# A change to a kernel

A Trainium2 kernel in raw Bass. Each change is traced through the code before it is run; then its result is given, and at the end why.

## The inputs

From the reference program:

~~~python
D_MODEL = 1024
BATCH = 1
SEQ = 256
DEPTH = 2
D_MIX = D_MODEL
SSD_INNER = D_MODEL // 2
SSD_HEAD_DIM = 64
SSD_HEADS = SSD_INNER // SSD_HEAD_DIM
SSD_GROUPS = 2
SSD_HEADS_PER_GROUP = SSD_HEADS // SSD_GROUPS
SSD_STATE = 64
SSD_CONV = 4
SSD_CHUNK = 128
SSD_CONV_DIM = SSD_INNER + 2 * SSD_GROUPS * SSD_STATE
DT_MIN = 0.001
DT_MAX = 0.1
MLA_HEADS = 4
MLA_Q_RANK = D_MODEL // 4
MLA_KV_RANK = D_MODEL // 8
MLA_NOPE = 64
MLA_ROPE = 32
MLA_V = 64
MLA_OUT = MLA_HEADS * MLA_V
MLA_SCALE = (MLA_NOPE + MLA_ROPE) ** -0.5
MLA_Q_BLOCK = 128
ROPE_THETA = 10000.0
GM_GROUPS = 4
GM_GROUP_DIM = 64
GM_WIDTH = GM_GROUPS * GM_GROUP_DIM
GM_CHUNK = 128
IN_SIZES = (SSD_INNER, SSD_INNER, SSD_GROUPS * SSD_STATE, SSD_GROUPS * SSD_STATE, SSD_HEADS,
            MLA_Q_RANK, MLA_KV_RANK, MLA_ROPE, GM_WIDTH, GM_WIDTH)
D_IN = sum(IN_SIZES)
D_FF = 2816
N_EXPERTS = 8
TOP_K = 2
DN_ALPHA = (2 * DEPTH) ** 0.25
DN_BETA = (8 * DEPTH) ** -0.25
LN_EPS = 1e-5
RMS_EPS = 1e-6
def setup_inputs(seed=0):
    out = dict(first_inputs(seed))
    for name, value in second_inputs(seed + 1).items():
        if name != "x":
            out[name + "_2"] = value
    return out
def setup_inputs(seed=0):
    import zlib
    import numpy as np
    out = dict(_drawn_inputs(seed))
    spreads = {}
    factors = {'ssd_conv_b': 3.813,
     'ssd_d': 4.956,
     'ssd_norm_w': 4.964,
     'mla_q_norm': 8.0,
     'mla_kv_norm': 8.0,
     'gm_ln_g': 8.0,
     'gm_ln_b': 8.0,
     'b_mod_2': 3.017,
     'norm_mix_2': 8.0,
     'moba_q_norm_2': 8.0,
     'moba_k_norm_2': 8.0,
     'moba_out_norm_2': 8.0,
     'diff_q_norm_2': 8.0,
     'diff_k_norm_2': 8.0,
     'diff_lambda_2': 4.617,
     'diff_subln_2': 8.0,
     'norm_ffn_2': 7.094}
    for name, (base, spread) in spreads.items():
        noise = np.random.default_rng([zlib.crc32(name.encode()), seed]).standard_normal(out[name].shape)
        drawn = base * np.exp(spread * noise) if base else spread * noise
        out[name] = __import__('jax').numpy.asarray(drawn.astype(out[name].dtype))
    for name, factor in factors.items():
        out[name] = (out[name] * factor).astype(out[name].dtype)
    return out
~~~

## The kernel

This version passes the check below. Parts that the changes do not touch are left out, as marked.

~~~python
from contextlib import ExitStack, nullcontext
import concourse.bass as bass
from concourse import mybir
F32 = mybir.dt.float32
I32 = mybir.dt.int32
F32R = mybir.dt.float32r
ALU = mybir.AluOpType
ACT = mybir.ActivationFunctionType
AXX = mybir.AxisListType.X
ALPHA = (2 * 2) ** 0.25
LAM_INIT = [0.2, 0.35550906759096926]
MLA_SCALE = 96 ** -0.5
NEG = -1e30
NS = 6
NH = 3
# ... lines 16 to 27 left out
    def last(self):
        return self.sem, self.n
class Counting:
    def wait_ge(self, sem, value):
        return self
    def then_inc(self, sem, by):
        return self
# ... lines 35 to 53 left out
        before, self.held[b] = self.held[b], key
# ... lines 55 to 58 left out
def hybrid_kernel(nc, a, out):
    ctx = ExitStack()
    with ctx:
        def sb(name, shape, dt=F32):
            return ctx.enter_context(nc.sbuf_tensor(name, shape, dt))
        def over(name, shape, offset):
            return nc.alloc_sbuf_tensor_at(name, shape, F32R, offset=offset)
        def sb_over(name, shape, name_r):
            at_ = (nc.sbuf_base + 31) // 32 * 32
            t = sb(name, shape)
            return t, over(name_r, shape, at_)
        when = {}
        def signal(name, by=1):
            return Signal(ctx.enter_context(nc.semaphore("s_" + name)), when, by)
# ... lines 73 to 79 stand in the diff
        PT, PTr = sb_over("PT", [128, 4304], "PTr")
        YK = sb("YK", [128, 2, 1024])
        at_qk = (nc.sbuf_base + 31) // 32 * 32
        QK = sb("QK", [128, 4, 4, 256])
# ... lines 84 to 113 left out
        st = sb("st", [128, 256])
# ... lines 115 to 122 stand in the diff
        sstat = sb("sstat", [128, 96])
# ... lines 124 to 127 left out
        R = Banks(bank[4:8])
# ... lines 129 to 140 left out
        QKf = QK[:, :, :, :].rearrange("p a b c -> p (a b c)")
# ... lines 142 to 147 left out
        YTf = YT[:, :, :].rearrange("p k c -> p (k c)")
# ... lines 149 to 176 left out
        ga_F = PTr[:, 0:1024].bitcast(F32).rearrange("p (q t j s) -> p q t j s", q=2, t=2, j=2)
# ... lines 178 to 185 stand in the diff
        lgT = PT[0:8, 3584:3840]
# ... lines 187 to 194 left out
        def stat(n, *name):
            if name not in columns:
                if column[0] + n > 256:
                    column[0] = 0
                columns[name] = st[:, column[0]:column[0] + n]
                column[0] += n
            return columns[name]
# ... lines 202 to 208 left out
        def sums_at(m, j):
            if m == 2 and j < 2:
                return YTf[:, 1024 * j:1024 * j + 1024], None
            if m == 6:
                return QKf[:, 1024 * j:1024 * j + 1024], None
            order = [0, 1, 4, 3, 5, 7] if j < 2 else [0, 1, 2, 3, 4, 5, 7]
            i = order.index(m)
            return acc_of(j), (order[i - 1], j) if i else None
        plan, where = [], {}
        def block(key, *parts):
            where[key] = len(plan)
            plan.append((key, parts))
# ... lines 221 to 257 left out
        def weave(main, extra, lead=2, tail=1):
# ... lines 259 to 271 left out
        for i, n in enumerate((0, 1, 1, 1, 1, 2, 2)):
            put_blocks(first_win[1 + i:2 + i] + own[i:i + 1] + next_[:n])
# ... lines 274 to 280 stand in the diff
        put_blocks(weave(ffn_blocks(*[(("moe", x), a["moe_w1"][0, x], a["moe_w3"][0, x], a["moe_w2"][0, x]) for x in range(8)]), mods((4, 2)), 6, 6))
        IN_MOE = [(4, 2)]
        WIN2 = [6, 7, 8, 9, 0, 1, 2, 3, 10, 11, 4, 5]
        for l in range(2):
            win2 = [(("win2", l, i), (kview(8, 256), krows(a["w_in_2"][l][:, 256 * i:256 * i + 256]))) for i in WIN2]
# ... lines 286 to 290 left out
        split = [key for key, _ in plan if key[0] != "mod" and key not in WHOLE]
# ... lines 292 to 299 stand in the diff
        TOGETHER = (1, 2, 3, 5, 6, 7)
# ... lines 301 to 330 left out
        main, many, few = Signals("main"), Signals("many"), Signals("few")
        s_acc, s_pool, s_drain = signal("acc"), signal("pool"), [signal("drain_" + e) for e in ("pe", "act", "dve")]
# ... lines 333 to 340 left out
        def at(*name):
            if counting[0]:
                return main.act.sem, 0
            return when[name]
# ... lines 345 to 348 left out
        def use_of(s, key):
            return "use", "main" if key in WHOLE else used_in(s, turn_of[key]), key
# ... lines 351 to 356 stand in the diff
# ... lines 357 to 359 left out
        def group_before(key, g):
            if g:
# ... lines 362 to 371 stand in the diff
                ps, before = R.take(key)
                if before is not None:
                    pe.wait_ge(*at("free", *before))
                return ps
            def psum2(*key):
                ps, before = R2.take(key)
                if before is not None:
                    pe.wait_ge(*at("free", *before))
                return ps
# ... lines 381 to 384 left out
            def product(ps, xh, xl, wh, wl, first, last):
                pe.matmul(ps, xh, wh, start=first, stop=False)
                pe.matmul(ps, xh, wl, start=False, stop=False)
                return pe.matmul(ps, xl, wh, start=False, stop=last)
            def busy(n, *free, ps=None):
                ps = ps or Y[0][0]
                for z in free:
                    pe.wait_ge(*at(*z))
                for _ in range(n):
                    pe.matmul(ps[:, 0:128], ones, ident, start=True, stop=True)
# ... lines 395 to 436 left out
            def summed(place):
                for m, j in sums.get(place, []):
# ... lines 439 to 447 left out
                    else:
                        pe.wait_ge(*at("acc", m, j))
                        for h in range(2):
# ... lines 451 to 462 stand in the diff
                            kc = 2 * kk + i
                            x = pe.transpose(ban[kk][:, 256 * i + 128 * t:256 * i + 128 * t + 128], src[:, t, 128 * kc:128 * kc + 128], ident)
                        if t:
                            x.then_inc(*main.turn((*key, "turned", kk)))
# ... lines 467 to 484 left out
            def last_blocks(name, l, *blocks):
                for i in blocks:
                    summed(turn_of[name, l, i])
                for t in range(2):
                    for h, i in ([(h, i) for i in blocks for h in range(2)] if t == 0 else [(h, i) for h in range(2) for i in blocks]):
# ... lines 490 to 495 left out
                        if i == blocks[-1]:
                            x.then_inc(*main.prod(("Y", name, l, t, h), *([("use", "main", (name, l, i))] if t and h else [])))
# ... lines 498 to 529 stand in the diff
                wh, wl = weights(s, *key, "w2", i)
# ... lines 531 to 603 left out
            def mixer1(l, m):
                M = ("m1", l)
                fresh = [True]
                def features_ready(kc):
# ... lines 608 to 613 stand in the diff
                    wh, wl = (w[:, 0:8 * n].rearrange("p (k c) -> p k c", k=8) for w in (wh, wl))
                    ps = psum(*M, "token", c0)
                    for t in range(2):
                        z = slice(128 * t, 128 * t + 128)
                        for kc in range(8):
                            features_ready(kc)
                            x = product(ps[:, n * t:n * t + n], hh[:, kc, z], hl[:, kc, z], wh[:, kc, :], wl[:, kc, :], kc == 0, kc == 7)
                    x.then_inc(*main.prod((*M, "token", c0), ("use", "main", ("win", l, c0))))
# ... lines 622 to 732 left out
                def whole_block(i, y_free, first):
# ... lines 734 to 744 left out
                    x.then_inc(*main.prod(("use", "main", key)))
# ... lines 746 to 752 stand in the diff
# ... lines 753 to 789 left out
                last_blocks("wout", l, 0, 1)
# ... lines 791 to 796 stand in the diff
                        psum2(*M, "proj", i)
# ... lines 798 to 809 left out
                def turn_group(gi):
                    for kk in range(2):
# ... lines 812 to 814 left out
                        for j in range(4):
                            k, t = 2 * kk + j // 2, j % 2
# ... lines 817 to 823 stand in the diff
# ... lines 824 to 865 left out
                to_features((*M, "yT"), YK, [[(*M, "moba", 1)]] * 2, (1,))
# ... lines 867 to 877 stand in the diff
                for t in range(2):
                    x = pe.transpose(ps[:, 8 * t:8 * t + 8], lgT[:, 128 * t:128 * t + 128], ident[0:8, 0:8])
                x.then_inc(*main.turn(("router turned",)))
# ... lines 881 to 1008 left out
            busy(18, ps=Y[1][1])
# ... lines 1010 to 1027 stand in the diff
            pe.wait_ge(*at("flag"))
# ... lines 1029 to 1043 left out
            for l in range(2):
# ... lines 1045 to 1047 left out
                else:
                    summed((m, "start"))
# ... lines 1050 to 1062 stand in the diff
            M = ("m1", l)
# ... lines 1064 to 1083 left out
        def scalar_program(act):
# ... lines 1085 to 1099 left out
            def sd(name, ss):
                act.wait_ge(*at(*name, "var"))
                act.activation(ss, ss, ACT.Sqrt).then_inc(*main.act((*name, "sd")))
            def summed(place):
                for m, j in sums.get(place, []):
                    if j == 2:
                        for h in range(2):
                            act.wait_ge(*at("gatesum", m, h))
                            if h == 0 and m >= NG:
                                act.wait_ge(*at("r", m - NG, 1, 1))
                            ps = R2.of("gatesum", 0, h) if m == 0 else R.of("gatesum", m, h)
                            act.activation(gate[m % NG][:, 512 * h:512 * h + 512], ps[:, :], ACT.Identity, bias=(ones[:, 0:1] if m < 4 else 0.0)).then_inc(
                                *main.act(("gate", m, h), ("free", "gatesum", m, h)))
# ... lines 1113 to 1117 left out
            def together(m):
                if m in TOGETHER:
                    act.wait_ge(*at("sum", m, 1))
                    act.activation(both[:, :], R.of("together", m)[:, 0:16], ACT.Copy).then_inc(*main.act(("sums", m), ("free", "together", m)))
# ... lines 1122 to 1138 stand in the diff
                    act.wait_ge(*at("h", m, "turned", odd))
# ... lines 1140 to 1142 left out
                    for i in range(2):
# ... lines 1144 to 1152 stand in the diff
                        act.wait_ge(*at(*M, "yT", "turned", kk))
# ... lines 1154 to 1159 left out
                    else:
                        act.wait_ge(*at(*M, "yT", 2 * kk + 1))
                    act.activation(hh[:, 2 * kk:2 * kk + 2, :], YT[:, 2 * kk:2 * kk + 2, :], ACT.Copy).then_inc(*main.act((*M, "yh", kk)))
# ... lines 1163 to 1169 stand in the diff
                    for h in range(len(results_of(g))):
                        act.wait_ge(*at(s.part, *key, "up", g, "w1"))
# ... lines 1172 to 1218 left out
            def mixer1(l, m):
                M = ("m1", l)
                pc = 41 * l
                def block(c0):
                    high_halves(main, ahead(turn_of["win", l, c0]))
                    summed(turn_of["win", l, c0])
                def token_block(c0, n):
                    act.wait_ge(*at(*M, "token", c0))
                    pv = R.of(*M, "token", c0)[:, 0:2 * n].rearrange("p (t c) -> p t c", t=2)
                    if c0 < 512:
                        act.activation(zc[:, :, c0:c0 + n], pv, ACT.Copy).then_inc(*main.act((*M, "z", c0), ("free", *M, "token", c0)))
                    else:
                        act.activation(P1[:, :, c0 - 1280:c0 - 1280 + n], pv, ACT.Copy).then_inc(*main.act((*M, "p1", c0), ("free", *M, "token", c0)))
# ... lines 1232 to 1328 left out
                def states():
                    act.wait_ge(*at(*M, "state"))
                    act.activation(S0[:, :], R2.of(*M, "state")[:, 0:256], ACT.Copy).then_inc(*main.act((*M, "S0"), ("free", *M, "state")))
                def scale(kc):
                    return pA[:, pc + 30 + kc:pc + 31 + kc]
# ... lines 1334 to 1340 stand in the diff
                token_block(1536, 256)
# ... lines 1342 to 1382 left out
# ... lines 1383 to 1390 stand in the diff
                        act.wait_ge(*at(*z))
                    act.activation(dst, R2.of(*M, "proj", i)[:, :].rearrange("p (t c) -> p t c", t=2), ACT.Copy).then_inc(
# ... lines 1393 to 1575 left out
            def rows(tile, landed, r0, src):
                act.dma_start(tile[r0:r0 + src.shape[0], 0:src.shape[1]], src).then_inc(*landed)
            for i in range(5):
                g, b = (a["ln0_g"], a["ln0_b"]) if i == 0 else (a["post_ln_g"][(i - 1) // 2, (i - 1) % 2], a["post_ln_b"][(i - 1) // 2, (i - 1) % 2])
                rows(prmD, s_pd(), 16 * i, g.rearrange("(k p) -> k p", p=128))
                rows(prmD, s_pd(("pD rows",)), 16 * i + 8, b.rearrange("(k p) -> k p", p=128))
# ... lines 1582 to 1587 stand in the diff
                rows(prmB, s_pb(), b0, a["norm_mix_2"][l].rearrange("(k p) -> k p", p=128))
                rows(prmB, s_pb(), b0 + 8, a["norm_ffn_2"][l].rearrange("(k p) -> k p", p=128))
# ... lines 1590 to 1599 stand in the diff
# ... lines 1600 to 1603 left out
# ... lines 1604 to 1611 stand in the diff
# ... lines 1612 to 1647 left out
        def vector_program(dve):
# ... lines 1649 to 1651 left out
            def settled():
                dve.wait_ge(*vec.last())
# ... lines 1654 to 1710 left out
            def low_halves(s, upto):
                while done[0] <= upto:
                    i = done[0]
                    n = where[split[i]]
                    while mods_left and where[mods_left[0]] < n:
                        gemv(mods_left.pop(0))
                    z = 1344 if split[i][0] == "win" and split[i][2] == 2048 else SLOT
                    dve.wait_ge(*at("hi", home(s, i), i))
                    hi = ring_hi[i % NH][:, 0:z].bitcast(F32)
                    dve.tensor_tensor(ring_lo[n % NS][:, 0:z], ring[n % NS][:, 0:z], hi, ALU.subtract).then_inc(*s.lo(("lo", home(s, i), i)))
                    done[0] += 1
            def rstd(name, ss, n, eps):
                settled()
                dve.tensor_scalar(ss, ss, 1.0 / n, eps, ALU.mult, ALU.add).then_inc(*vec((*name, "var")))
                dve.wait_ge(*at(*name, "sd"))
                dve.reciprocal(ss, ss).then_inc(*vec())
            def statistics(i, t, h, src, ready):
                dve.wait_ge(*at(*ready))
                dve.bn_stats(stat(12, "ln bs", i, t)[:, 6 * h:6 * h + 6], src[:, t, 512 * h:512 * h + 512]).then_inc(*vec())
# ... lines 1730 to 1744 stand in the diff
                    dve.wait_ge(*at("xn", i, t))
# ... lines 1746 to 1763 stand in the diff
                    dve.wait_ge(*at("cols", m, 1))
                    ps = R.of("h", m, kk)
                    for i in range(2):
# ... lines 1767 to 1773 stand in the diff
# ... lines 1774 to 1796 left out
            def boundary(m, y_of, ready):
                for t in range(2):
                    for h in range(2):
# ... lines 1800 to 1823 stand in the diff
# ... lines 1824 to 1837 left out
                    for h in range(len(results_of(g))):
                        dve.wait_ge(*at(s.part, *key, "uh", g, h))
                        dve.tensor_tensor(ful[g % 2][:, 2 * h:2 * h + 2, :], fu[g % 2][:, 2 * h:2 * h + 2, :],
# ... lines 1841 to 1848 stand in the diff
# ... lines 1849 to 1914 left out
            def mixer1(l, m):
# ... lines 1916 to 1920 left out
                def block(name, i):
                    low_halves(main, ahead(turn_of[name, l, i]))
                    summed(turn_of[name, l, i])
# ... lines 1924 to 2076 left out
                def outputs():
# ... lines 2078 to 2084 left out
                    dve.tensor_tensor(YK[:, :, 0:512].rearrange("p t (g d) -> p t g d", g=2), xtok[:, :, :].rearrange("p t (g d) -> p t g d", g=2),
                                      bc(ss.rearrange("p (t g) -> p t g", t=2).unsqueeze(3), [128, 2, 2, 256]), ALU.mult).then_inc(*vec((*M, "ssd")))
                def late_features():
                    dve.wait_ge(*at(*M, "yT", "turned", 2))
# ... lines 2089 to 2095 stand in the diff
                latents()
# ... lines 2097 to 2134 left out
            def mixer2(l, m):
                M = ("m2", l)
                def block(name, i):
                    summed(turn_of[name, l, i])
                    low_halves(main, ahead(turn_of[name, l, i]))
# ... lines 2140 to 2183 left out
                def diff_normed():
                    ss = stat(8, *M, "diff", "ss")
                    dve.wait_ge(*at(*M, "diff", "sd"))
                    dve.reciprocal(ss, ss).then_inc(*vec())
                    settled()
                    y4 = YK[:, :, 512:1024].rearrange("p t (h d) -> p t h d", h=4)
# ... lines 2190 to 2196 stand in the diff
                block("win2", 8)
# ... lines 2198 to 2262 left out
                dve.tensor_copy(lgT, R.of("router")[0:8, 0:256]).then_inc(*vec(("router rows made",), ("free", "router")))
# ... lines 2264 to 2376 left out
                    dve.tensor_tensor(U[:, 0:c], su[:, 0:c], R.of("up", G, "w3")[:, 0:c], ALU.mult).then_inc(*s.vec(("few", "u", G), ("free", "up", G, "w3")))
# ... lines 2378 to 2434 left out
# ... lines 2435 to 2444 stand in the diff
            summed((0, "end"))
# ... lines 2446 to 2455 stand in the diff
# ... lines 2456 to 2481 left out
            for t in range(2):
# ... lines 2483 to 2500 stand in the diff
                summed((m, "end"))
# ... lines 2502 to 2511 left out
        def gpsimd_program(pool):
# ... lines 2513 to 2589 left out
            def after_mixer1(l):
                M = ("m1", l)
                pool.wait_ge(*at(*M, "yT", "turned", 1))
# ... lines 2593 to 2598 stand in the diff
# ... lines 2599 to 2620 left out
# ... lines 2621 to 2626 stand in the diff
            edges(1)
# ... lines 2628 to 2633 stand in the diff
# ... lines 2634 to 2745 left out
~~~

## The check

Each version is built for the chip and then run in the instruction-level simulator with its race detector on. The run must end, and the outputs must be finite and agree with the reference within bounds. A version can fail by a data race, a semaphore race, a deadlock, NaN or inf, wrong values, a read of memory that it has not written, or a refusal by the build. The simulator fills memory that was never written with NaN and refuses most reads of bytes that still belong to an earlier tile. The race detector takes semaphore waits and drains, with what follows from them, as order. Queue order serves between TensorE's matmuls and transposes, except in the row-tile case below; on another engine it does not order a compute instruction's write after an earlier compute instruction's read, whatever the distance. It also counts as data races, when nothing orders them, two engines on one PSUM bank and 32-partition quadrant, reads included; two matmuls from different row tiles of one tiling mode into one bank and quadrant; and two Pool instructions in which different Q7 cores both read or both write the same 16 partitions, the cores being counted from each operand's start partition. A wait on an engine's compute instruction covers its earlier compute instructions. Most reads of SBUF or PSUM bytes last written under another tensor's name are refused, padding included.

## Change 1, to the kernel above

~~~diff
--- before.py
+++ after.py
@@ -73,7 +73,7 @@
         ring, ring_lo = zip(*[sb_over(f"ring{i}", [128, SLOT], f"ring_lo{i}") for i in range(NS)])
         ring_hi = [sb(f"ring_hi{i}", [128, SLOT], F32R) for i in range(NH)]
         X = sb("X", [128, 2, 1024])
-        hT, hl = sb_over("hT", [128, 8, 256], "hl")
+        hA, hl = sb_over("hA", [128, 8, 256], "hl")
         hh = sb("hh", [128, 8, 256], F32R)
         XN, xl = sb_over("XN", [128, 2, 1024], "xl")
         YT, yl = sb_over("YT", [128, 8, 256], "yl")
@@ -115,8 +115,8 @@
         pos = sb("pos", [128, 2], I32)
         rp2 = sb("rp2", [128, 2, 2, 8])
         mlaw = sb("mlaw", [128, 1280])
-        rtr, rtl = sb_over("rtr", [128, 8, 8], "rtl")
-        rth = sb("rth", [128, 8, 8], F32R)
+        rtr = sb("rtr", [128, 8, 8])
+        eps = sb("eps", [128, 2])
         comb = sb("comb", [128, 2, 8])
         st2 = sb("st2", [128, 48])
         flag = sb("flag", [128, 1], I32)
@@ -178,8 +178,9 @@
         GT = PTr[:, 1024:1536].rearrange("p (j t) -> p j t", j=2)
         yh, ylo = PTr[:, 1536:2560], PTr[:, 2560:3584]
         U = PT[:, 3584:4096]
-        hTf, hlf = (v[:, :, :].rearrange("p k c -> p (k c)") for v in (hT, hl))
-        hg = [QKf[:, 1024 * j:1024 * j + 1024].rearrange("p (k s) -> p k s", k=8) for j in range(2)] + [hTf[:, 1024:2048].rearrange("p (k s) -> p k s", k=8)]
+        hAf, hlf = (v[:, :, :].rearrange("p k c -> p (k c)") for v in (hA, hl))
+        hT = QKf[:, 2048:4096].rearrange("p (k c) -> p k c", k=8)
+        hg = [QKf[:, 1024 * j:1024 * j + 1024].rearrange("p (k s) -> p k s", k=8) for j in range(2)] + [hAf[:, 1024:2048].rearrange("p (k s) -> p k s", k=8)]
         hgl = [hgl2[:, j] for j in range(2)] + [hlf[:, 1024:2048].rearrange("p (k s) -> p k s", k=8)]
         hgh = [hgh2[:, j] for j in range(2)] + [hlf[:, 0:1024].rearrange("p (k s) -> p k s", k=8)]
         xh = hh[:, :, :].rearrange("p (t k) c -> p t (k c)", t=2)
@@ -274,7 +275,10 @@
             next_ = next_[n:]
         put_blocks(first_win[8:] + rowblocks(("wout", 0), a["w_out"][0]))
         ON_PE = [("mod", 0, 0, 0), ("mod", 0, 1, 0)] + [("mod", 0, 2, p) for p in range(4)]
-        WHOLE = [("wout", l, i) for l in range(2) for i in (2, 3)]
+        FIRST = {("win", 0, 1280): ("win", 0, 1536), ("ffn", 0, "w1", 0, 0): ("ffn", 0, "w1", 0, 1), ("win", 1, 1280): ("win", 1, 1536),
+                 ("win2", 0, 6): ("win2", 0, 7), ("ffn2", 0, "w1", 0, 0): ("ffn2", 0, "w1", 0, 1),
+                 ("win2", 1, 6): ("win2", 1, 7), ("ffn2", 1, "w1", 0, 0): ("ffn2", 1, "w1", 0, 1)}
+        WHOLE = [("wout", l, i) for l in range(2) for i in (2, 3)] + list(FIRST)
         put_blocks(weave(ffn_blocks((("ffn", 0), a["ffn_w1"][0], a["ffn_w3"][0], a["ffn_w2"][0])),
                          mods((1, 2), (4, 0), (4, 1), (2, 0), (2, 1), (2, 2), (3, 0), (3, 1))))
         put_blocks(weave(win_blocks(1) + rowblocks(("wout", 1), a["w_out"][1]), mods((3, 2))))
@@ -292,8 +296,8 @@
         turn_of = {key: i for i, key in enumerate(split)}
         moe0, moe1 = turn_of["moe", 0, "w1", 0, 0], turn_of["moe", 7, "w2", 10]
         EARLY = 2
-        STAGE = [("win", 0, 1280), ("ffn", 0, "w1", 0, 0), ("win", 1, 1280), ("moe", 0, "w1", 0, 0),
-                 ("win2", 0, 6), ("ffn2", 0, "w1", 0, 0), ("win2", 1, 6), ("ffn2", 1, "w1", 0, 0)]
+        STAGE = [("win", 0, 1536), ("ffn", 0, "w1", 0, 1), ("win", 1, 1536), ("moe", 0, "w1", 0, 0),
+                 ("win2", 0, 7), ("ffn2", 0, "w1", 0, 1), ("win2", 1, 7), ("ffn2", 1, "w1", 0, 1)]
         END = [("wout", 0, 1), ("ffn", 0, "w2", 10), ("wout", 1, 1), ("moe", 0, "w1", 0, 0),
                ("wout2", 0, 1), ("ffn2", 0, "w2", 10), ("wout2", 1, 1), ("ffn2", 1, "w2", 10)]
         sums = {}
@@ -351,6 +355,8 @@
         def tile_of(i):
             return ring_hi[i % NH], ring_lo[where[split[i]] % NS]
         def feeds(s, key):
+            if key in FIRST:
+                return turn_of[FIRST[key]] + 1
             i = turn_of[key]
             return min(i + 2, moe1) if moe0 <= i <= moe1 else ahead(i)
         def buffers_before(key, g):
@@ -362,10 +368,12 @@
                 return key, g - 1
             return (("moe", key[1] - 1), 5) if key[0] == "moe" and key[1] else None
         def ahead(i, look=2):
-            for k in range(i + 2, i + look + 1):
-                if k >= len(split) or (split[k][0:2] != split[i][0:2] and split[k][0] in ("win", "ffn", "win2", "ffn2", "moe")):
+            for k in range(i + 1, i + look + 1):
+                if k >= len(split) or k != moe0 and (split[k][0:2] != split[i][0:2] and split[k][0] in ("win", "ffn", "win2", "ffn2", "moe")):
                     return min(k - 1, len(split) - 1)
             return min(i + look, len(split) - 1, moe0 + EARLY - 1 if i < moe0 else len(split))
+        def order_of(m):
+            return (2, 3, 0, 1) if m in (1, 5, 7) else (0, 1, 2, 3)
         def tensor_program(pe):
             R.start()
             def psum(*key):
@@ -451,12 +459,14 @@
                             ps = psum("gatesum", m, h)
                             x = pe.matmul(ps[:, :], ones, v[:, 512 * h:512 * h + 512], start=True, stop=True)
                             x.then_inc(*main.small(("gatesum", m, h), ("sum", m, j)))
-            def to_features(key, src, ready, steps=range(4)):
+            def to_features(key, src, ready, steps=range(4), second_half=None):
                 ban = {}
                 for t in range(2):
                     for name in ready[t]:
                         pe.wait_ge(*at(*name))
                     for kk in steps:
+                        if t and kk == 2 and second_half:
+                            pe.wait_ge(*at(*second_half))
                         if t == 0:
                             ban[kk] = psum(*key, kk)
                         for i in range(2):
@@ -498,32 +508,46 @@
                         elif t and h:
                             x.then_inc(*main.prod(("use", "main", (name, l, i))))
             def swiglu(s, keys, m, y_free):
-                groups = [(key, g) for key in keys for g in range(6)]
+                groups, unready = [(key, g) for key in keys for g in range(6)], [0, 1, 2, 3]
                 for G, (key, g) in enumerate(groups):
                     for n in ("w1", "w3"):
-                        up(s, key, g, n, m, G == 0 and n == "w1")
+                        up(s, key, g, n, m, unready)
                     if G:
                         before, b = groups[G - 1]
                         last = G == len(groups) - 1
                         for i in results_of(b)[:1 if last else 2]:
                             down(s, before, i, range(2), y_free[before])
                 last_down(s, key)
-            def up(s, key, g, n, m, fresh):
-                if n == "w1" and key[0] != "moe":
+            def up(s, key, g, n, m, unready):
+                if n == "w1" and key[0] != "moe" and (*key, n, g, 0) not in FIRST:
                     summed(turn_of[(*key, n, g, 0)])
                 ban = [psum(s.part, *key, "up", g, n, h) for h in range(len(results_of(g)))]
                 steps = 8 // len(halves_of(g))
                 for k in halves_of(g):
+                    if (*key, n, g, k) in FIRST:
+                        first_up((*key, n, g, k), m, ban)
+                        continue
                     wh, wl = weights(s, *key, n, g, k)
                     wh, wl = (w[:, :].rearrange("p (k c) -> p k c", k=steps) for w in (wh, wl))
                     for c in range(2 * len(ban)):
                         ps, z = ban[c // 2][:, 256 * (c % 2):256 * (c % 2) + 256], slice(128 * c, 128 * c + 128)
                         for q in range(steps):
                             kc = steps * k + q
-                            if fresh and c == 0 and kc % 2 == 0:
+                            if kc // 2 in unready:
                                 pe.wait_ge(*at("h", m, kc // 2))
+                                unready.remove(kc // 2)
                             x = product(ps, wh[:, q, z], wl[:, q, z], hh[:, kc, :], hl[:, kc, :], kc == 0 and c % 2 == 0, kc == 7 and c % 2 == 1)
                     x.then_inc(*s.prod(("use", s.part, (*key, n, g, k)), (s.part, *key, "up", g, n)))
+            def first_up(key, m, ban):
+                w = ring[where[key] % NS][:, :].rearrange("p (k c) -> p k c", k=4)
+                pe.wait_ge(*at("arrived", where[key]))
+                for c in range(4):
+                    for kc in range(4):
+                        if c == 0:
+                            pe.wait_ge(*at("hT", m, kc))
+                        x = pe.matmul(ban[c // 2][:, 256 * (c % 2):256 * (c % 2) + 256], w[:, kc, 128 * c:128 * c + 128], hT[:, kc, :],
+                                      start=kc == 0 and c % 2 == 0, stop=False)
+                x.then_inc(*main.prod(("use", "main", key)))
             def down(s, key, i, tiles, y_free):
                 if key[0] != "moe" and 0 in tiles:
                     summed(turn_of[(*key, "w2", i)])
@@ -608,6 +632,17 @@
                     if fresh[0] and kc % 2 == 0:
                         pe.wait_ge(*at("h", m, kc // 2))
                         fresh[0] = kc < 6
+                def first_block():
+                    key = "win", l, 1280
+                    w = ring[where[key] % NS][:, :].rearrange("p (k c) -> p k c", k=8)
+                    ps = psum(*M, "token", 1280)
+                    pe.wait_ge(*at("arrived", where[key]))
+                    for t in range(2):
+                        for kc in range(8):
+                            if t == 0:
+                                pe.wait_ge(*at("hT", m, kc))
+                            x = pe.matmul(ps[:, 256 * t:256 * t + 256], hT[:, kc, 128 * t:128 * t + 128], w[:, kc, :], start=kc == 0, stop=kc == 7)
+                    x.then_inc(*main.prod((*M, "token", 1280), ("use", "main", key)))
                 def token_block(c0, n):
                     summed(turn_of["win", l, c0])
                     wh, wl = weights(main, "win", l, c0)
@@ -746,7 +781,7 @@
                 def gate_block(p):
                     if l == 0:
                         first_gate(p)
-                token_block(1280, 256)
+                first_block()
                 token_block(1536, 256)
                 gate_block(0)
                 feature_block(512)
@@ -791,6 +826,17 @@
             def mixer2(l, m):
                 M = ("m2", l)
                 fresh = [True]
+                def first_project():
+                    key = "win2", l, 6
+                    w = ring[where[key] % NS][:, :].rearrange("p (k c) -> p k c", k=8)
+                    ps = psum2(*M, "proj", 6)
+                    pe.wait_ge(*at("arrived", where[key]))
+                    for t in range(2):
+                        for kc in range(8):
+                            if t == 0:
+                                pe.wait_ge(*at("hT", m, kc))
+                            x = pe.matmul(ps[:, 256 * t:256 * t + 256], hT[:, kc, 128 * t:128 * t + 128], w[:, kc, :], start=kc == 0, stop=kc == 7)
+                    x.then_inc(*main.prod((*M, "proj", 6), ("use", "main", key)))
                 def project(i, tiles=range(2)):
                     if 0 in tiles:
                         summed(turn_of["win2", l, i])
@@ -817,7 +863,8 @@
                             x = pe.transpose(ps[:, 128 * j:128 * j + 128], GB[:, gi % 2, t, 128 * k:128 * k + 128], ident)
                         x.then_inc(*main.turn((*M, "group turned", gi, kk)))
                 R2.start()
-                for i in (6, 7, 8, 9):
+                first_project()
+                for i in (7, 8, 9):
                     project(i)
                 turn_group(2)
                 project(0)
@@ -867,11 +914,10 @@
                 last_blocks("wout2", l, 0, 1)
             def router():
                 ps = psum("router")
-                pe.wait_ge(*at("router weights"))
+                pe.wait_ge(*at("router rows"))
                 for kc in range(8):
-                    if kc % 2 == 0:
-                        pe.wait_ge(*at("h", 3, kc // 2))
-                    x = product(ps[0:8, 0:256], rth[:, kc, :], rtl[:, kc, :], hh[:, kc, :], hl[:, kc, :], kc == 0, kc == 7)
+                    pe.wait_ge(*at("hT", 3, kc))
+                    x = pe.matmul(ps[0:8, 0:256], rtr[:, kc, :], hT[:, kc, :], start=kc == 0, stop=kc == 7)
                 x.then_inc(*main.small(("router",)))
                 ps = psum("router turned")
                 pe.wait_ge(*at("router rows made"))
@@ -1010,18 +1056,18 @@
             mixer1(0, 0)
             summed((0, "end"))
             together(1)
-            to_features(("h", 1), XN, [[("xn", 1, 0)], [("xn", 1, 1)]])
-            busy(6, ("r", 0, 0, 0))
+            to_features(("h", 1), XN, [[("xn", 1, 0)], [("xn", 1, 1, 0)]], second_half=("xn", 1, 1, 1))
+            busy(2, ("r", 0, 0, 0))
             swiglu(main, [("ffn", 0)], 1, {("ffn", 0): [("r", 0, t, h) for t in range(2) for h in range(2)]})
             summed((1, "end"))
             together(2)
-            to_features(("h", 2), XN, [[("xn", 2, 0)], [("xn", 2, 1)]])
-            busy(6, ("r", 1, 0, 0))
+            to_features(("h", 2), XN, [[("xn", 2, 0)], [("xn", 2, 1, 0)]], second_half=("xn", 2, 1, 1))
+            busy(2, ("r", 1, 0, 0))
             mixer1(1, 2)
             summed((2, "end"))
             together(3)
-            to_features(("h", 3), XN, [[("xn", 3, 0)], [("xn", 3, 1)]])
-            busy(6, ("r", 2, 0, 0))
+            to_features(("h", 3), XN, [[("xn", 3, 0)], [("xn", 3, 1, 0)]], second_half=("xn", 3, 1, 1))
+            busy(2, ("r", 2, 0, 0))
             router()
             gather_first(0)
             gather_first(1)
@@ -1050,13 +1096,13 @@
                     busy(20)
                     busy(14, ("xn", 4, 0))
                     busy(14, ("x", 4, 0))
-                to_features(("h", m), XN, [[("n", m, 0)], [("n", m, 1)]])
-                busy(6, *([("r", 5, 0, 0)] if l else []))
+                to_features(("h", m), XN, [[("n", m, 0)], [("n", m, 1, 0)]], second_half=("n", m, 1, 1))
+                busy(2, *([("r", 5, 0, 0)] if l else []))
                 mixer2(l, m)
                 summed((m, "end"))
                 together(m + 1)
-                to_features(("h", m + 1), XN, [[("n", m + 1, 0)], [("n", m + 1, 1)]])
-                busy(6, ("r", m, 0, 0))
+                to_features(("h", m + 1), XN, [[("n", m + 1, 0)], [("n", m + 1, 1, 0)]], second_half=("n", m + 1, 1, 1))
+                busy(2, ("r", m, 0, 0))
                 swiglu(main, [("ffn2", l)], m + 1, {("ffn2", l): [("r", m, t, h) for t in range(2) for h in range(2)]})
                 summed((m + 1, "end"))
         def mla_heads(l):
@@ -1122,17 +1168,30 @@
             def layer_norm(i):
                 roots_next()
                 for t in range(2):
-                    sd(("ln", i, t), stat(4, "ln", i)[:, 2 * t + 1:2 * t + 2])
+                    mv = stat(4, "ln", i)[:, 2 * t:2 * t + 2]
+                    act.wait_ge(*at("ln", i, t, "var"))
+                    act.activation(mv[:, 1:2], mv[:, 1:2], ACT.Sqrt, bias=eps[:, 0:1]).then_inc(*main.act(("ln", i, t, "sd")))
+                    if i and t == 0:
+                        act.wait_ge(*at("ln", i, 0, "offset"))
+                        act.activation(XN[:, 0, :], XN[:, 0, :], ACT.Identity, bias=stat(1, "ln offset", i), scale=mv[:, 1:2]).then_inc(*main.act(("xn", i, 0)))
                 together(i)
             def rms_rows(m, ready):
                 roots_next()
                 ss = stat(4, "rms", m)
                 for t in range(2):
                     for h in range(2):
-                        c = slice(512 * h, 512 * h + 512)
+                        c, v = slice(512 * h, 512 * h + 512), ss[:, 2 * t + h:2 * t + h + 1]
                         act.wait_ge(*at(*ready(t, h)))
-                        act.activation(XN[:, t, c], X[:, t, c], ACT.Square, accum_out=ss[:, 2 * t + h:2 * t + h + 1]).then_inc(*main.act(("rms", m, t)))
-                    sd(("rms", m, t), ss[:, 2 * t:2 * t + 1])
+                        act.activation(XN[:, t, c], X[:, t, c], ACT.Square, accum_out=v).then_inc(*main.act())
+                        act.wait_ge(*main.act.last())
+                        if h == 0:
+                            act.activation(v, v, ACT.Identity, bias=eps[:, 1:2], scale=1.0 / 1024).then_inc(*main.act())
+                        else:
+                            act.wait_ge(*main.act.last())
+                            act.activation(v, v, ACT.Sqrt, bias=ss[:, 2 * t:2 * t + 1], scale=1.0 / 1024).then_inc(*main.act(("rms", m, t, "sd")))
+                    if t == 0:
+                        act.wait_ge(*at("rms", m, 0, "root"))
+                        act.activation(XN[:, 0, :], X[:, 0, :], ACT.Copy, scale=ss[:, 1:2]).then_inc(*main.act(("n", m, 0)))
                 together(m)
             def modulated(m):
                 for odd in (1, 3):
@@ -1144,9 +1203,9 @@
                         kc = 2 * odd + i
                         x = act.activation(hT[:, kc, :], ps[:, 256 * i:256 * i + 256], ACT.Identity, bias=cols[:, m, kc:kc + 1], scale=cols[:, m, 8 + kc:9 + kc])
                         x.then_inc(*main.act(("hT", m, kc), ("free", "h", m, odd)))
-                    for kk in (odd - 1, odd):
-                        act.wait_ge(*at("hT", m, 2 * kk + 1))
-                        act.activation(hh[:, 2 * kk:2 * kk + 2, :], hT[:, 2 * kk:2 * kk + 2, :], ACT.Copy).then_inc(*main.act(("hh", m, kk)))
+                for kk in order_of(m):
+                    act.wait_ge(*at("hT", m, 2 * kk + 1))
+                    act.activation(hh[:, 2 * kk:2 * kk + 2, :], hT[:, 2 * kk:2 * kk + 2, :], ACT.Copy).then_inc(*main.act(("hh", m, kk)))
             def mixed(M, steps, scale):
                 for kk in steps:
                     if kk < 2:
@@ -1163,7 +1222,7 @@
             def swiglu(s, *keys):
                 groups = [(key, g) for key in keys for g in range(6)]
                 for G, (key, g) in enumerate(groups):
-                    if key[0] != "moe":
+                    if key[0] != "moe" and g:
                         summed(turn_of[(*key, "w1", g, 0)])
                     for k in halves_of(g):
                         high_halves(s, feeds(s, (*key, "w1", g, k)))
@@ -1334,7 +1393,7 @@
                 def out_block(i):
                     high_halves(main, ahead(turn_of["wout", l, i]))
                     summed(turn_of["wout", l, i])
-                block(1280)
+                high_halves(main, turn_of["win", l, 1536] + 1)
                 token_block(1280, 256)
                 time_steps()
                 block(1536)
@@ -1383,8 +1442,11 @@
             def mixer2(l, m):
                 M = ("m2", l)
                 def project(i, dst, *waits, at_once=False):
-                    summed(turn_of["win2", l, i])
-                    if not at_once:
+                    if i == 6:
+                        high_halves(main, turn_of["win2", l, 7] + 1)
+                    else:
+                        summed(turn_of["win2", l, i])
+                    if i != 6 and not at_once:
                         high_halves(main, ahead(turn_of["win2", l, i]))
                     act.wait_ge(*at(*M, "proj", i))
                     for z in waits:
@@ -1582,6 +1644,7 @@
             act.wait_ge(*at("c turned"))
             act.activation(csil[:, :], R.of("c")[:, 0:16], ACT.Silu).then_inc(*main.act(("c silu",), ("free", "c")))
             act.wait_ge(*at("cst"))
+            act.wait_ge(*at("eps"))
             layer_norm(0)
             for l in range(2):
                 b0 = 18 * l
@@ -1590,10 +1653,9 @@
                 for h in range(2):
                     rows(prmB[:, 64 * h:64 * h + 64], s_pb(), b0 + 16, a["moba_out_norm_2"][l:l + 1, :])
                 rows(prmB, s_pb(("pB rows",)), b0 + 17, a["diff_subln_2"][l:l + 1, :])
-            high_halves(main, 0)
             summed((0, "start"))
             modulated(0)
-            high_halves(main, 2)
+            high_halves(main, 1)
             act.wait_ge(*at("angles"))
             for i, z in ((1, slice(544, 560)), (0, slice(576, 592))):
                 x = act.activation(rp2[:, i, :, :], PT[:, z].rearrange("p (t c) -> p t c", t=2), ACT.Sin)
@@ -1604,8 +1666,6 @@
             summed((0, "end"))
             layer_norm(1)
             modulated(1)
-            act.wait_ge(*at("router rows"))
-            act.activation(rth[:, :, :], rtr[:, :, :], ACT.Copy).then_inc(*main.act(("router hi",)))
             swiglu(main, ("ffn", 0))
             summed((1, "end"))
             layer_norm(2)
@@ -1730,15 +1790,22 @@
             def spread(i, t):
                 mv = stat(4, "ln", i).rearrange("p (t c) -> p t c", t=2)
                 settled()
-                dve.bn_aggr(mv[:, t, :], stat(12, "ln bs", i, t)).then_inc(*vec())
-                settled()
-                dve.tensor_scalar(mv[:, t, 1:2], mv[:, t, 1:2], 1e-5, None, ALU.add).then_inc(*vec(("ln", i, t, "var")))
-            def normalized(i, t, src):
+                dve.bn_aggr(mv[:, t, :], stat(12, "ln bs", i, t)).then_inc(*vec(("ln", i, t, "var")))
+            def root_of(i, t):
                 mv = stat(4, "ln", i).rearrange("p (t c) -> p t c", t=2)
                 dve.wait_ge(*at("ln", i, t, "sd"))
                 dve.reciprocal(mv[:, t, 1:2], mv[:, t, 1:2]).then_inc(*vec())
                 settled()
-                dve.tensor_scalar(XN[:, t, :], src[:, t, :], mv[:, t, 0:1], mv[:, t, 1:2], ALU.subtract, ALU.mult).then_inc(*vec(("xn", i, t)))
+                return mv
+            def offset(i):
+                mv = root_of(i, 0)
+                dve.scalar_tensor_tensor(stat(1, "ln offset", i), mv[:, 0, 0:1], -1.0, mv[:, 0, 1:2], ALU.mult, ALU.mult).then_inc(*vec(("ln", i, 0, "offset")))
+            def normalized(i, t, src):
+                mv = root_of(i, t)
+                for h in range(2):
+                    c = slice(512 * h, 512 * h + 512)
+                    dve.tensor_scalar(XN[:, t, c], src[:, t, c], mv[:, t, 0:1], mv[:, t, 1:2], ALU.subtract, ALU.mult).then_inc(
+                        *vec(("xn", i, t, h), *([("xn", i, t)] if h else [])))
             def layer_rows(i, rows, tiles=range(2), s=main):
                 dve.wait_ge(*at("ln rows", i))
                 for t in tiles:
@@ -1746,18 +1813,17 @@
                     dve.tensor_tensor(X[:, t, :], XN[:, t, :], rows[:, 0, :], ALU.mult).then_inc(*s.vec())
                     dve.wait_ge(*s.vec.last())
                     dve.tensor_tensor(X[:, t, :], X[:, t, :], rows[:, 1, :], ALU.add).then_inc(*s.vec(("x", i, t)))
-            def mean_square(m, t):
-                ss = stat(4, "rms", m)
-                dve.wait_ge(*at("rms", m, t))
-                dve.tensor_tensor(ss[:, 2 * t:2 * t + 1], ss[:, 2 * t:2 * t + 1], ss[:, 2 * t + 1:2 * t + 2], ALU.add).then_inc(*vec())
+            def root(m, t):
+                v = stat(4, "rms", m)[:, 2 * t + 1:2 * t + 2]
+                dve.wait_ge(*at("rms", m, t, "sd"))
+                dve.reciprocal(v, v).then_inc(*vec(("rms", m, t, "root")))
+                return v
+            def scaled(m):
+                v = root(m, 1)
                 settled()
-                dve.tensor_scalar(ss[:, 2 * t:2 * t + 1], ss[:, 2 * t:2 * t + 1], 1.0 / 1024, 1e-6, ALU.mult, ALU.add).then_inc(*vec(("rms", m, t, "var")))
-            def scaled(m, t):
-                ss = stat(4, "rms", m)
-                dve.wait_ge(*at("rms", m, t, "sd"))
-                dve.reciprocal(ss[:, 2 * t:2 * t + 1], ss[:, 2 * t:2 * t + 1]).then_inc(*vec())
-                settled()
-                dve.tensor_scalar(XN[:, t, :], X[:, t, :], ss[:, 2 * t:2 * t + 1], None, ALU.mult).then_inc(*vec(("n", m, t)))
+                for h in range(2):
+                    c = slice(512 * h, 512 * h + 512)
+                    dve.tensor_scalar(XN[:, 1, c], X[:, 1, c], v, None, ALU.mult).then_inc(*vec(("n", m, 1, h)))
             def modulated(m):
                 for kk in (0, 2):
                     dve.wait_ge(*at("h", m, "turned", kk))
@@ -1767,7 +1833,7 @@
                         kc = 2 * kk + i
                         x = dve.tensor_scalar(hT[:, kc, :], ps[:, 256 * i:256 * i + 256], cols[:, m, 8 + kc:9 + kc], cols[:, m, kc:kc + 1], ALU.mult, ALU.add)
                         x.then_inc(*vec(("hT", m, kc), ("free", "h", m, kk)))
-                for kk in range(4):
+                for kk in order_of(m):
                     z = slice(2 * kk, 2 * kk + 2)
                     dve.wait_ge(*at("hh", m, kk))
                     dve.tensor_tensor(hl[:, z, :], hT[:, z, :], hh[:, z, :].bitcast(F32), ALU.subtract).then_inc(*vec(("h", m, kk)))
@@ -1800,24 +1866,22 @@
                         residual(m, t, h, y_of, ready)
                         statistics(m + 1, t, h, XN, ("r", m, t, h))
                         if t == 1 and h == 0:
-                            normalized(m + 1, 0, XN)
+                            offset(m + 1)
                     spread(m + 1, t)
                 normalized(m + 1, 1, XN)
             def rms_boundary(m, y_of, ready):
                 for h in range(2):
                     residual(m, 0, h, y_of, ready)
-                mean_square(m + 1, 0)
                 residual(m, 1, 0, y_of, ready)
-                scaled(m + 1, 0)
+                root(m + 1, 0)
                 residual(m, 1, 1, y_of, ready)
-                mean_square(m + 1, 1)
-                scaled(m + 1, 1)
+                scaled(m + 1)
             def sums_in(t, h):
                 return Y[t][h][:, :]
             def swiglu(s, *keys):
                 groups = [(key, g) for key in keys for g in range(6)]
                 for G, (key, g) in enumerate(groups):
-                    if key[0] != "moe":
+                    if key[0] != "moe" and g:
                         summed(turn_of[(*key, "w1", g, 0)])
                     for n in ("w1", "w3"):
                         for k in halves_of(g):
@@ -1841,8 +1905,8 @@
                                           fuh[g % 2][:, 2 * h:2 * h + 2, :].bitcast(F32), ALU.subtract).then_inc(*s.vec((s.part, *key, "u", g, h)))
                     for x, i in last[early:]:
                         result_block(s, x, i)
-                    if key[0] == "ffn" and g == 2:
-                        layer_rows(1, YK, (1,))
+                    if key[0] == "ffn" and g in (2, 3):
+                        layer_rows(1, YK, (3 - g,))
                     if key[0] == "moe" and g == 0 and key[1]:
                         kept(key[1] - 1)
                 result_block(s, key, 10)
@@ -2089,7 +2153,7 @@
                     for i in range(2):
                         x = dve.tensor_copy(YT[:, 4 + i, :], R.of(*M, "yT", 2)[:, 256 * i:256 * i + 256])
                     x.then_inc(*vec(("y", "wout", l, 2), ("free", *M, "yT", 2)))
-                block("win", 1280)
+                low_halves(main, turn_of["win", l, 1536] + 1)
                 layer_rows(m, rows1, (0,))
                 time_steps()
                 block("win", 1536)
@@ -2190,7 +2254,7 @@
                     dve.tensor_tensor(y4, y4, bc(ss.rearrange("p (t h) -> p t h", t=2).unsqueeze(3), [128, 2, 4, 128]), ALU.mult).then_inc(*vec((*M, "diff")))
                 def evac(dst, src):
                     return dve.tensor_scalar(dst, src, pB[:, 18 * l + 17:18 * l + 18], 1.0 - LAM_INIT[l], ALU.mult, ALU.mult)
-                block("win2", 6)
+                low_halves(main, turn_of["win2", l, 7] + 1)
                 block("win2", 7)
                 sums_of_squares(2)
                 normed(2)
@@ -2435,10 +2499,9 @@
             parameters("pD", pD, Y[1][0][:, 0:80])
             for _ in range(3):
                 gemv(mods_left.pop(0))
-            low_halves(main, 0)
             summed((0, "start"))
             modulated(0)
-            low_halves(main, 2)
+            low_halves(main, 1)
             parameters("pA", pA, Y[1][0][:, 128:210])
             parameters("pB", pB, Y[1][0][:, 256:292])
             mixer1(0, 0)
@@ -2446,10 +2509,7 @@
             boundary(0, sums_in, lambda t, h: [("Y", "wout", 0, t, h)])
             together(1)
             modulated(1)
-            dve.wait_ge(*at("router hi"))
-            dve.tensor_tensor(rtl[:, :, :], rtr[:, :, :], rth[:, :, :].bitcast(F32), ALU.subtract).then_inc(*vec(("router weights",)))
             swiglu(main, ("ffn", 0))
-            layer_rows(1, YK, (0,))
             summed((1, "end"))
             boundary(1, sums_in, lambda t, h: [("main", "ffn", 0, "result", t, h)])
             together(2)
@@ -2483,18 +2543,16 @@
                 for h in range(2):
                     statistics(4, t, h, XN, ("r", 3, t, h))
                 spread(4, t)
-            for t in range(2):
-                normalized(4, t, XN)
+            offset(4)
+            normalized(4, 1, XN)
             layer_rows(4, YTr)
             for l in range(2):
                 m = 4 + 2 * l
                 if l:
                     together(m)
                 else:
-                    for t in range(2):
-                        mean_square(4, t)
-                        scaled(4, t)
-                    low_halves(main, moe1 + 1)
+                    root(4, 0)
+                    scaled(4)
                     summed((m, "start"))
                 modulated(m)
                 mixer2(l, m)
@@ -2593,6 +2651,9 @@
                 ln_rows(2 * l + 1, YK, a["post_ln_g"][l, 0], a["post_ln_b"][l, 0])
                 pool.wait_ge(*at("Y", "wout", l, 1, 1))
                 ln_rows(2 * l + 2, YTr if l else rows1, a["post_ln_g"][l, 1], a["post_ln_b"][l, 1])
+            for z, v in ((0, 1e-5), (1, 1e-6)):
+                x = pool.memset(eps[:, z:z + 1], v)
+            x.then_inc(*s_pool(("eps",)))
             bias(0, 0, 1, 2)
             pool.wait_ge(*at("arrived", 1))
             pool.dma_start(pos[:, :], a["positions_2"][0].rearrange("(t p) -> p t", p=128), allow_slow_non_contiguous=True).then_inc(*s_ang())
@@ -2621,6 +2682,7 @@
             pool.wait_ge(*at("m1", 0, "ws turned"))
             spatial_rows(1)
             after_mixer1(0)
+            pool.wait_ge(*at("h", 1, 1))
             bias(4, 0, 1)
             bias(2, 0, 1, 2)
             bias(3, 0, 1, 2)
@@ -2628,6 +2690,7 @@
             after_mixer1(1)
             bias(4, 2)
             bias(5, 0, 1, 2)
+            pool.wait_ge(*at("h", 5, 1))
             bias(6, 0, 1, 2)
             bias(7, 0, 1, 2)
         def sync_program(sp):
~~~

### Trace

1. The hunks, in order.
- Allocation: `hT` becomes `hA`, with `hl` over it; `rtl` and `rth` go, `eps` comes.
- Views: `hT = QKf[:, 2048:4096]`; `hg[2]` moves to `hAf`.
- Plan: `FIRST` blocks join `WHOLE` and leave `split`; `STAGE`, `feeds` and `ahead` change; `order_of` is new.
- PE: `second_half`, `first_up`, `first_block`, `first_project`, an fp32 router, `unready`, fewer `busy`.
- ACT: `layer_norm` normalises tile 0; `rms_rows` takes root and scale; `modulated` defers `hh`; the `high_halves` bounds move.
- DVE: `offset`, `root`, `scaled`, halved normalisation; `order_of`; the `layer_rows(1, ...)` calls move; router halves go.
- Pool: `eps` memsets and two waits on `h`.

2. Space. Two [128, 8, 8] tiles (256 bytes each per partition) give way to one [128, 2]; `hT` takes existing QK bytes. The total falls.

3. Why move `hT`? `hT, hl = sb_over(...)` put both on the same bytes, so `hl = hT - hh` destroyed `hT`. The new fp32 blocks read `hT` while `hl` is being made, so they need separate bytes. QK is 4*4*256 = 4096 elements; `hT` takes 2048 to 4095, `hg[0]`, `hg[1]` and the sums of m=6 take 0 to 2047. They are disjoint. `hT` is written and read as QK, while `hl` keeps its own name.

4. Does mixer2 overwrite `hT` in QK too early? QK[:, 2] and QK[:, 3] are exactly these bytes. If ACT evacuated proj 6 into them, DVE's subtraction could still be reading. `turn_group` transposes `GB[:, gi % 2, t, 128 * k ...]`, so projections appear to land in GB, with QK ([4 groups, 4 chunks, 256 tokens]) holding the turned groups. The evacuating line's destination is left out. On PE `turn_group(2)` follows `project(7)`, the first ordinary project, which carries the waits for `("h", m, ...)`. A write into QK after "group turned" therefore follows DVE's last read and `first_project`.

5. Next `hT` write against older readers. Modulated m waits for `("h", m, "turned", kk)`, a PE transpose issued after all earlier matmuls. The Trainium skill states that TensorE matmuls complete in program order, so earlier `hT`, `hh` and `hl` reads are finished, and PE had waited on DVE's earlier `h`. This closes for ACT and DVE writes.

6. `modulated` by hand, m=1, order 2, 3, 0, 1. ACT writes kc 2, 3, 6, 7; DVE writes 0, 1, 4, 5. ACT's `hh` for kk=2 waits for `hT` 5, from DVE, covering 4. For kk=3 it waits for its own 7. DVE subtracts kk=2 after `hh` 2, which carries its own `hT` writes back. Both engines finish `hT` before `hh`, so no cycle.

7. `first_up`. SLOT/4 gives 512 columns for ffn, four slices of 128. Bank c//2 is started at kc=0 of even c; odd c finds clear bits and overwrites. The second half runs kc 4 to 7 with `start` false and stops at kc=7, odd c. `unready` begins [0,1,2,3]: w1 half 1 waits for 2 and 3, w3 half 0 waits for 0 and 1. Every `hh`/`hl` read has a wait. Weights are DMA-written under `ring`, with a wait on "arrived".

8. `first_block` and `first_project`: t=1 starts again in the same bank, clearing bits but not the finished t=0 data, as the Trainium skill describes. All eight `hT` waits occur at t=0. Each issues `("use", "main", key)`, which `use_of` expects for WHOLE keys, so the ring slot is released.

9. Turns. FIRST keys have no `turn_of`. PE's `up` tests `not in FIRST`; ACT and DVE use `and g`; mixers call with 1536 or 7. `feeds` returns `turn_of[FIRST[key]] + 1`. `ahead` at the last block of a section now stops at that block, except just before the MoE (`k != moe0`); where it stops, the next section's opening call prepares two. With NH = 3 those two fit. For ffn, `summed` at g=0 is skipped by all three engines alike; the placement of sums is left out.

10. LN boundary. ACT t=0: waits "var", Sqrt(var + eps) with `eps[:, 0:1]`, then waits "offset". DVE: after spread(0), residual(1,0), statistics, then `offset` waits "sd", takes the reciprocal, settles, forms -mean*rstd. ACT computes x*rstd + offset, the same value. DVE's statistics reads of XN[:, 0] precede "offset" and had settled. Names: `xn` i 0 from ACT, `xn` i 1 and halves from DVE. i=0 takes neither, since `if i and t == 0`; DVE's `normalized` serves both tiles there. For 4, `offset(4)` and `normalized(4, 1)` match.

11. RMS. h=0: v0 = sum/1024 + 1e-6 after a wait on the Square; h=1: sqrt(sum/1024 + v0) after a wait covering both. DVE's `root` inverts column 2t+1, and ACT's Copy uses `ss[:, 1:2]`, the same column. The Copy overwrites ACT's Square scratch in XN[:, 0] after waits on it. DVE's `root(m+1, 0)` comes after residual(1,0), which needs no ACT output of t=1, so there is no cycle. DVE writes XN[:, 1] after sd of t=1.

12. Halved waits: `second_half` is taken at t=1, kk=2, whose first column is 512, exactly where the second half begins. Correct.

13. `eps`: both memsets precede the increment; ACT waits on `eps` before `layer_norm(0)`. Bytes are initialised before the first read. No later writer.

14. Router. `rtr` is covered by "router rows", `hT` by eight waits. Does losing PE's wait on `("h", 3, ...)` uncover later writers of `hh` or `hl` (`xh`, `hg[2]`)? The lgT copy runs on DVE after modulated(3), so anything after "router rows made" also follows the subtraction. A writer waiting only on `("router",)` would be exposed, but those lines are left out.

15. `layer_rows(1, YK, (3 - g,))` runs t=1 at g=2, t=0 at g=3, once each, both before boundary(1). The two added Pool waits on `("h", 1, 1)` and `("h", 5, 1)` name DVE's last `h` in that order; nothing in that chain awaits the later biases at m=1 or m=5. No cycle appears.

16. Four new one-column stats may shift the wrap at 256 in `st`; the total cannot be formed.

17. Weighing. The riskiest access is `hT` in QK's upper half; PE's `h` waits before `turn_group(2)` close it as far as printed. What stays open is hidden sum placement, writers after the router and overlays at `at_qk`. No printed line gives a failure, so the forecast is a pass.

Verdict before the run: it passes the check (chance of passing: 70 in 100).

### Result

The version failed with a data race.

~~~text
RaceCondition: Single-core race (core 0)
WRITE(QK) without proper synchronization with prior op READ(QK) which is PE instruction #7483, but this WRITE is only synchronized with PE instructions through #7468.
Prior Instruction I-30629 :  PE Matmult out=[dt.float32@bank5_set+256:[[512, 128], [1, 256]]] in=[dt.float32@QK_set+2048:[[4096, 128], [1, 256]], dt.float32@ring5_set+384:[[2048, 128], [1, 128]]] start_tensor_calc=False stop_tensor_calc=False tile_size=(128, 128) tile_position=(0, 0) 
Current Instruction I-1863 :  PL Memset wait:S[s_main_prod]>=93 out=[dt.float32@QK_set+2048:[[4096, 128], [1, 1024]]] mode=Const constant=0  update:S[s_pool]++1
~~~

## Trying a fix

Step 3 counts the m=6 sums as QK 0 to 2047, but `sums_at` has no `j < 2` for m=6: j=2 takes `QKf[:, 2048:3072]`, inside the new `hT`. The write is a Pool memset of 1024 elements at QK+2048, likely made by `bias(6, 0, 1, 2)`. The read is `first_up`, kc=0, c=3: QK+2048 moving, ring5+384 stationary, bank5+256. `("h", 5, 1)` follows the turns of h 5 but no `first_up` matmul. That fits #7468 as the last transpose: two `busy` matmuls and twelve of `first_up` then precede #7483. `hT = QKf[:, 2048:4096]` set it off. A later wait alone would cure this pair, yet `modulated(6)` could still overwrite a sum not yet read. So m=6, j=2 needs other bytes. `YTf` already carries sums beside the same `swiglu` code for m=2.

~~~diff
--- before.py
+++ after.py
@@ -212,5 +212,5 @@
                 return YTf[:, 1024 * j:1024 * j + 1024], None
             if m == 6:
-                return QKf[:, 1024 * j:1024 * j + 1024], None
+                return (YTf[:, 0:1024] if j == 2 else QKf[:, 1024 * j:1024 * j + 1024]), None
             order = [0, 1, 4, 3, 5, 7] if j < 2 else [0, 1, 2, 3, 4, 5, 7]
             i = order.index(m)
~~~

The sum no longer shares bytes with `hT`, and `QKf` keeps only j=0 and j=1, below 2048. Pool's wait on `("h", 5, 1)` follows the stage 4 products that read `YT` or `yl`. No space is added. The risks are a left-out line that addresses the m=6 sum directly, or an early use of `YT` in the second `mixer2` before the gate sum is read. Faults hidden behind the first also remain possible, so a pass is only moderately likely. Chance of passing: 64 in 100.

The patched version passed the check.

The run confirms that the patched version passes the simulator's check; it was not run on a chip. The patch cures the fault: the m=6, j=2 sum leaves `hT`'s bytes, and no wait is added. It gives up 1024 elements of `YT` for that sum. That `YT` is free until the sum is read was a guess at left-out lines. The danger named for `modulated(6)` was likewise a guess, and no run tested a later Pool wait instead.

## Why change 1 failed

The deciding rule comes from the check: only waits and drains, with what follows from them, order Pool against PE. The Trainium skill's big-picture page likewise says that engines run in parallel and that unsynchronised access to one memory is a real hazard. A chip could therefore multiply by zeroed activations (not run). Before the change `hT` lay outside QK, so the same memset did not touch it.

The trace in hindsight. Step 3 went wrong: "`hg[0]`, `hg[1]` and the sums of m=6 take 0 to 2047". It took j below 2 for granted.

Step 15 tested `("h", 5, 1)` only for a cycle and never asked which `hT` readers it leaves out. `first_up` answers that: DVE signals `("h", 5, 1)` after waits on `hh`, and none of these waits follows the matmuls of `first_up`. Step 17's "PE's `h` waits before `turn_group(2)` close it as far as printed" looked at mixer2 and missed this reader, and its "No printed line gives a failure" falls too.

Step 2 miscounted: `sb_over` lays `rtl` on the bytes of `rtr`, so removing both halves frees only the 256 bytes of `rth`. The total still falls.

Step 14's suspicion about writers after the router named no fault, and the patched version leaves those lines as they are.

To carry over. When a buffer moves onto part of another tensor, evaluate every index the other users of that tensor take, j = 2 included. Then check that each writer there is ordered against every reader of the moved buffer, directly or through other waits, among them matmuls that the same change lets start earlier.
